# Two-layer model: convolution, gated feed-forward, differential attention, top-two expert mixture

A Trainium2 kernel in Tile, and a series of changes to it. Each change is traced through the code, then its result is given.

The kernel carries 256 tokens, in two blocks of 128 partitions, through a convolution mixer with a gated feed-forward layer, then through differential attention with eight experts of which each token uses two. A `Stream` object loads weight units into eight `raw` buffers and splits each into a high and a low F32R part, and the Tensor engine accumulates three products per weight tile in PSUM banks. The Vector engine does most elementwise work, including `rsqrt`, which refines a bit-level guess twice, while the Scalar engine does activations and copies, and the GpSimd queue issues the gain loads. Waits are derived from the reads and writes of each tile, and a tile of a tag gets a slot at its first write once an earlier tile has released one. Each expert handles its first 128 tokens in the main loop, and a loop under `tc.If(flag > P)` handles any beyond that.

## The inputs

The reference program's inputs, by name, type and shape:

~~~text
x: float32 [1, 256, 1024]
positions: int32 [1, 256]
norm_mix: float32 [2, 1024]
norm_ffn: float32 [2, 1024]
conv_in: float32 [1, 1024, 3072]
conv_w: float32 [1, 3, 1024]
conv_out: float32 [1, 1024, 1024]
attn_in: float32 [1, 1024, 3072]
q_norm: float32 [1, 64]
k_norm: float32 [1, 64]
lam_q1: float32 [1, 64]
lam_k1: float32 [1, 64]
lam_q2: float32 [1, 64]
lam_k2: float32 [1, 64]
subln: float32 [1, 128]
attn_out: float32 [1, 1024, 1024]
ffn_w1: float32 [1, 1024, 2816]
ffn_w3: float32 [1, 1024, 2816]
ffn_w2: float32 [1, 2816, 1024]
router: float32 [1, 1024, 8]
moe_w1: float32 [1, 8, 1024, 3584]
moe_w3: float32 [1, 8, 1024, 3584]
moe_w2: float32 [1, 8, 3584, 1024]
~~~

## The kernel

This version passes the check below.

~~~python
import math
from contextlib import ExitStack
import numpy as np
import concourse.bass as bass
import concourse.tile as tile
from concourse import mybir
from concourse.bass import ds
from concourse._compat import with_exitstack
F32 = mybir.dt.float32
F32R = mybir.dt.float32r
I32 = mybir.dt.int32
BF16 = mybir.dt.bfloat16
AF = mybir.ActivationFunctionType
OP = mybir.AluOpType
AX = mybir.AxisListType
ET = mybir.EngineType
PSUM = bass.MemoryType.PSUM
P = 128
D = 1024
KD = D // P
NT = 256
NB = NT // P
DFF = 2816
KF = DFF // P
NE = 8
DFE = 3584
KE = DFE // P
NH = 8
HD = 64
ROT = 16
THETA = 500000.0
EPS = 1e-6
LAMBDA_INIT = 0.8 - 0.6 * math.exp(-0.3 * 1)
UNIT = 2048
HALF = UNIT // 2
RAW = 8
SPL = 3
GB = 4
def _round12(v):
    m, e = math.frexp(v)
    return math.ldexp(round(m * 4096.0), e - 12)
def _turn_parts(n):
    from fractions import Fraction
    pi = Fraction(3141592653589793238462643383279502884197169399375105820974944592307816406286,
                  10 ** 75)
    c = 1 / (2 * pi)
    out = []
    for _ in range(n):
        v = _round12(float(c))
        out.append(v)
        c -= Fraction(v)
    return out
@with_exitstack
def kernel_body(ctx: ExitStack, tc: tile.TileContext, x_in, positions, norm_mix, norm_ffn, conv_in,
                       conv_w, conv_out, attn_in, q_norm, k_norm, lam_q1, lam_k1, lam_q2, lam_k2, subln,
                       attn_out, ffn_w1, ffn_w3, ffn_w2, router, moe_w1, moe_w3, moe_w2, out):
    nc = tc.nc
    V, S, T = nc.vector, nc.scalar, nc.tensor
    const = ctx.enter_context(tc.tile_pool(name="const", bufs=1))
    small = ctx.enter_context(tc.tile_pool(name="small", bufs=2))
    rawp = ctx.enter_context(tc.tile_pool(name="raw", bufs=RAW))
    splp = ctx.enter_context(tc.tile_pool(name="spl", bufs=2 * SPL))
    work = ctx.enter_context(tc.tile_pool(name="work", bufs=2))
    psum = ctx.enter_context(tc.tile_pool(name="psum", bufs=4, space=PSUM))
    def mm_bank(name="mm"):
        return psum.tile([P, 512], F32, name=name, tag="mm", bufs=4)
    def yd_bank(name="yd"):
        return psum.tile([P, 512], F32, name=name, tag="yd", bufs=2)
    def tp_bank(name="tp"):
        return psum.tile([P, 512], F32, name=name, tag="tp", bufs=2)
    def tok(b):
        return slice(b * P, (b + 1) * P)
    def bcast(ap, off, n):
        return bass.AP(tensor=ap.tensor, offset=ap.offset + off, ap=[[0, P], [1, n]])
    def split(hi, lo, src):
        S.activation(hi, src, AF.Copy)
        V.tensor_tensor(lo, src, hi.bitcast(F32), op=OP.subtract)
    class Stream:
        def __init__(self, units):
            self.units = units
            self.raw = {}
            self.spl = {}
            self.nd = 0
            self.ns = 0
            self.done = 0
        def dma_to(self, j):
            while self.nd <= min(j, len(self.units) - 1):
                src, nk, nf = self.units[self.nd]
                r = rawp.tile([P, UNIT], F32, name="raw", tag="raw")
                nc.sync.dma_start(r[:, :nk * nf].rearrange("p (k f) -> p k f", k=nk), src)
                self.raw[self.nd] = r
                self.nd += 1
        def split_to(self, j):
            while self.ns <= min(j, len(self.units) - 1):
                i = self.ns
                self.dma_to(i)
                _, nk, nf = self.units[i]
                n = nk * nf // 2
                r = self.raw.pop(i)
                parts = []
                for h in range(2):
                    hi = splp.tile([P, HALF], F32R, name="whi", tag="whi")
                    lo = splp.tile([P, HALF], F32R, name="wlo", tag="wlo")
                    split(hi[:, :n], lo[:, :n], r[:, h * n:(h + 1) * n])
                    parts.append([t[:, :n].rearrange("p (k f) -> p k f", k=nk // 2) for t in (hi, lo)])
                self.spl[i] = parts
                self.ns += 1
                self.dma_to(i + RAW)
        def get(self, i):
            self.split_to(i)
            return self.spl[i]
        def release(self, ahead=SPL):
            self.spl.pop(self.done)
            self.done += 1
            self.split_to(self.done - 1 + ahead)
    def cols(w, c0, cw, k0, nk):
        return (w[k0 * P:(k0 + nk) * P, c0:c0 + cw].rearrange("(k p) f -> p k f", p=P), nk, cw)
    def down_units(w, k0, k1):
        return [cols(w, 0, D, k, 2) for k in range(k0, k1, 2)]
    ci, co = conv_in[0], conv_out[0]
    f1, f3, f2 = ffn_w1[0], ffn_w3[0], ffn_w2[0]
    ai, ao = attn_in[0], attn_out[0]
    units = []
    for j in range(4):
        for part in (1, 2, 0):
            units.append(cols(ci, part * D + j * 256, 256, 0, KD))
    units += down_units(co, 0, KD)
    FCH = [(c0, min(512, DFF - c0)) for c0 in range(0, DFF, 512)]
    FPARTS = [(0, 3), (3, len(FCH))]
    for n0, n1 in FPARTS:
        for c0, cw in FCH[n0:n1]:
            nk = min(KD, UNIT // cw)
            for w in (f1, f3):
                for k0 in range(0, KD, nk):
                    units.append(cols(w, c0, cw, k0, nk))
        units += down_units(f2, 4 * n0, min(4 * n1, KF))
    for c0 in (0, 1024, 2048, 512, 1536, 2560):
        for k0 in (0, 4):
            units.append(cols(ai, c0, 512, k0, 4))
    units += down_units(ao, 0, KD)
    ECH = DFE // 512
    def expert_units(w1, w3, w2):
        us = []
        for n in range(ECH):
            for w in (w1, w3):
                for k0 in (0, 4):
                    us.append(cols(w, n * 512, 512, k0, 4))
            if n >= 1:
                us += down_units(w2, 4 * n - 4, 4 * n)
        return us + down_units(w2, KE - 4, KE)
    for e in range(NE):
        units += expert_units(moe_w1[0, e], moe_w3[0, e], moe_w2[0, e])
    st = Stream(units)
    x = const.tile([P, NB, D], F32)
    xf = x_in.rearrange("o (b p) d -> (o b) p d", p=P)
    outf = out.rearrange("o (b p) d -> (o b) p d", p=P)
    gains = {}
    def load_gain(key, ap, row):
        g = work.tile([P, D], F32, name="gain", tag="gain", bufs=1)
        nc.gpsimd.dma_start(g, bcast(ap, row * D, D))
        gains[key] = g
    phases = ctx.enter_context(ExitStack())
    hp = phases.enter_context(tc.tile_pool(name="hp", bufs=1))
    ph1 = ctx.enter_context(ExitStack())
    p1 = ph1.enter_context(tc.tile_pool(name="p1", bufs=1))
    jp = p1.tile([P, P], I32)
    nc.gpsimd.iota(jp, pattern=[[1, P]], base=0, channel_multiplier=-1)
    ident = const.tile([P, P], F32)
    V.tensor_scalar(ident, jp, 0.0, None, op0=OP.is_equal)
    nc.sync.dma_start(x[:, 0, :], xf[0])
    nc.sync.dma_start(x[:, 1, :], xf[1])
    load_gain("conv", norm_mix, 0)
    st.dma_to(0)
    rows = p1.tile([24, P], F32)
    nc.sync.dma_start(rows, conv_w.rearrange("o l (k p) -> (o l k) p", p=P))
    posi = p1.tile([P, NB], I32)
    nc.sync.dma_start(posi, positions.rearrange("o (b p) -> p (o b)", p=P))
    rows2 = p1.tile([3 + KD, P], F32)
    for c in range(2):
        nc.sync.dma_start(rows2[0:1, c * HD:(c + 1) * HD], q_norm)
        nc.sync.dma_start(rows2[1:2, c * HD:(c + 1) * HD], k_norm)
    nc.sync.dma_start(rows2[2:3, :], subln)
    nc.sync.dma_start(rows2[3:3 + KD, :], norm_ffn[1:2].rearrange("l (k p) -> (l k) p", p=P))
    grot = p1.tile([P, 2, ROT], F32)
    lams = p1.tile([P, 4, HD], F32)
    nc.sync.dma_start(grot[:, 0, :], bcast(q_norm, 0, ROT))
    nc.sync.dma_start(grot[:, 1, :], bcast(k_norm, 0, ROT))
    for i, a in enumerate((lam_q1, lam_k1, lam_q2, lam_k2)):
        nc.sync.dma_start(lams[:, i, :], bcast(a, 0, HD))
    rsb = p1.tile([P, KD, NE], F32)
    nc.sync.dma_start(rsb, router[0].rearrange("(k p) e -> p k e", p=P))
    st.dma_to(RAW - 1)
    warm = const.tile([P, 1], F32)
    V.memset(warm, 0.0)
    S.activation(warm, warm, AF.Silu)
    slot1 = const.tile([P, P], F32)
    nc.gpsimd.iota(slot1, pattern=[[1, P]], base=1, channel_multiplier=0, allow_small_or_imprecise_dtypes=True)
    jme = p1.tile([P, NE, NE], F32)
    nc.gpsimd.iota(jme, pattern=[[-1, NE], [1, NE]], base=0, channel_multiplier=0,
                   allow_small_or_imprecise_dtypes=True)
    lower = const.tile([P, NE, NE], F32)
    tri = const.tile([P, P], BF16)
    ones = const.tile([P, P], BF16)
    def rsqrt(m, n):
        def t_(name, dt=F32):
            return small.tile([P, n], dt, name=name, tag=f"{name}{n}")
        yi = t_("ry", I32)
        V.tensor_scalar(yi, m.bitcast(I32), -0.5, float(0x5f3759df), op0=OP.mult, op1=OP.add)
        y = yi.bitcast(F32)
        for _ in range(2):
            r = t_("rt")
            if n == 1:
                V.scalar_tensor_tensor(r, y, m, y, op0=OP.mult, op1=OP.mult)
            else:
                V.tensor_tensor(r, y, m, op=OP.mult)
                V.tensor_tensor(r, r, y, op=OP.mult)
            p = t_("rp")
            V.tensor_scalar(p, r, 0.375, -1.25, op0=OP.mult, op1=OP.add)
            q = t_("rq")
            V.tensor_tensor(q, p, r, op=OP.mult)
            y2 = t_("rz")
            V.scalar_tensor_tensor(y2, q, 1.875, y, op0=OP.add, op1=OP.mult)
            y = y2
        return y
    ys = {}
    def mean_square(b, y):
        ss = small.tile([P, 2], F32, name="ss", tag="ss")
        for i in range(2):
            c = slice(i * 512, (i + 1) * 512)
            S.activation(y[:, c], x[:, b, c], AF.Square, scale=D ** -0.5, accum_out=ss[:, i:i + 1])
        m = small.tile([P, 1], F32, name="ms", tag="ms")
        V.tensor_scalar(m, ss[:, 0:1], ss[:, 1:2], EPS, op0=OP.add, op1=OP.add)
        return m
    def norm_pre(b, key):
        y = work.tile([P, D], F32, name="y", tag="y")
        rstd = rsqrt(mean_square(b, y), 1)
        for i in range(2):
            c = slice(i * 512, (i + 1) * 512)
            V.scalar_tensor_tensor(y[:, c], x[:, b, c], rstd, gains[key][:, c], op0=OP.mult, op1=OP.mult)
        ys[b] = y
        return rstd
    def transpose4(src, c0=0):
        tp = tp_bank()
        for c in range(4):
            T.transpose(tp[:, c * P:(c + 1) * P], src[:, (c0 + c) * P:(c0 + c + 1) * P], ident)
        return tp.rearrange("p (c t) -> p c t", c=4)
    def norm_T(b, hh, hl):
        for q in range(2):
            c = slice(4 * q, 4 * q + 4)
            split(hh[:, c, tok(b)], hl[:, c, tok(b)], transpose4(ys[b], 4 * q))
    def proj(outs, xt, w, tsl, first, last):
        cw = w[0][0].shape[2] // len(outs)
        nk = w[0][0].shape[1]
        for h, (hi, lo) in enumerate(w):
            for kk in range(nk):
                xh, xl, c = xt(h * nk + kk)
                a, l = xh[:, c, tsl], xl[:, c, tsl]
                for i, o in enumerate(outs):
                    T.matmul(o, lhsT=a, rhs=hi[:, kk, i * cw:(i + 1) * cw], start=first and h + kk == 0, stop=False)
                for i, o in enumerate(outs):
                    T.matmul(o, lhsT=a, rhs=lo[:, kk, i * cw:(i + 1) * cw], start=False, stop=False)
                for i, o in enumerate(outs):
                    T.matmul(o, lhsT=l, rhs=hi[:, kk, i * cw:(i + 1) * cw], start=False,
                             stop=last and h == 1 and kk == nk - 1)
    def whole(xh, xl, k0=0):
        return lambda k: (xh, xl, k0 + k)
    def chunked(tiles, k0):
        return lambda k: (*tiles[(k0 + k) // 4], (k0 + k) % 4)
    def order(n, lead_in, lead_out):
        lead_out = min(lead_out, n - lead_in)
        seq = []
        for i0, i1, step in ((0, lead_in, lead_in), (lead_in, n - lead_out, 1), (n - lead_out, n, lead_out)):
            for i in range(i0, i1, max(step, 1)):
                for b in range(NB):
                    seq += [(b, j) for j in range(i, i + step)]
        return seq
    def add_x(b, banks):
        for i, bank in enumerate(banks):
            V.tensor_tensor(x[:, b, i * 512:(i + 1) * 512], bank, x[:, b, i * 512:(i + 1) * 512], op=OP.add)
    class Down:
        def __init__(self, u0, nu, xt):
            self.u0, self.nu, self.xt = u0, nu, xt
            self.banks = {}
        def step(self, b, i):
            if i == 0:
                f = yd_bank if b == 0 else mm_bank
                self.banks[b] = [f("yd0"), f("yd1")]
            proj(self.banks[b], self.xt(2 * i), st.get(self.u0 + i), tok(b), i == 0, i == self.nu - 1)
            if i == self.nu - 1:
                add_x(b, self.banks[b])
            if b == NB - 1:
                st.release()
    def hpair():
        return (hp.tile([P, KD, NT], F32R, name="hh", tag="hh"), hp.tile([P, KD, NT], F32R, name="hl", tag="hl"))
    later = prepare_attention(dict(nc=nc, V=V, S=S, T=T, const=const, p1=p1, posi=posi, grot=grot, lams=lams, rows2=rows2,
                                   ident=ident, tp_bank=tp_bank, rsb=rsb, jme=jme, lower=lower, jp=jp, tri=tri,
                                   ones=ones), got := {})
    def spare(n):
        for _ in range(n):
            next(later, None)
    with ph1:
        hh, hl = hpair()
        for b in range(NB):
            norm_pre(b, "conv")
        for b in range(NB):
            norm_T(b, hh, hl)
        st.split_to(SPL - 1)
        load_gain("ffn", norm_ffn, 0)
        tpc = tp_bank()
        T.transpose(tpc[:, 0:24], rows, ident[:24, :24])
        cw_col = const.tile([P, 24], F32)
        V.tensor_copy(cw_col, tpc[:, 0:24])
        def gtile():
            return (p1.tile([P, 4, NT], F32R, name="gh", tag="gh", bufs=GB),
                    p1.tile([P, 4, NT], F32R, name="gl", tag="gl", bufs=GB))
        def cproj(u):
            parts = st.get(u)
            bank = mm_bank()
            for m in range(2):
                o = bank[:, m * NT:(m + 1) * NT]
                for k in range(KD):
                    hi, lo = parts[k // 4]
                    w = hi[:, k % 4, m * P:(m + 1) * P]
                    T.matmul(o, lhsT=w, rhs=hh[:, k, :], start=k == 0, stop=False)
                    T.matmul(o, lhsT=w, rhs=hl[:, k, :], start=False, stop=False)
                    T.matmul(o, lhsT=lo[:, k % 4, m * P:(m + 1) * P], rhs=hh[:, k, :], start=False,
                             stop=k == KD - 1)
            st.release()
            return bank
        zt = {}
        for j in range(4):
            pc = cproj(3 * j)
            csb = work.tile([P, 512], F32, name="csb", tag="w0")
            S.activation(csb, pc, AF.Copy)
            spare(2)
            pv = cproj(3 * j + 1)
            u = p1.tile([P, 2, NT + 2], F32, name="u", tag="u")
            V.memset(u[:, :, 0:1], 0.0)
            V.memset(u[:, :, NT + 1:NT + 2], 0.0)
            V.tensor_tensor(u[:, :, 1:NT + 1], pv.rearrange("p (m t) -> p m t", m=2),
                            csb.rearrange("p (m t) -> p m t", m=2), op=OP.mult)
            cv = work.tile([P, 2, NT], F32, name="cv", tag="w1")
            for m in range(2):
                wc = [cw_col[:, jj * 8 + 2 * j + m:jj * 8 + 2 * j + m + 1] for jj in range(3)]
                V.tensor_scalar(cv[:, m, :], u[:, m, 0:NT], wc[0], None, op0=OP.mult)
                for jj in (1, 2):
                    V.scalar_tensor_tensor(cv[:, m, :], u[:, m, jj:jj + NT], wc[jj], cv[:, m, :],
                                           op0=OP.mult, op1=OP.add)
            spare(2)
            pb = cproj(3 * j + 2)
            z = work.tile([P, 2, NT], F32, name="z", tag="w0")
            V.tensor_tensor(z, pb.rearrange("p (m t) -> p m t", m=2), cv, op=OP.mult)
            if j % 2 == 0:
                zt[j // 2] = gtile()
            c = slice(2 * (j % 2), 2 * (j % 2) + 2)
            split(zt[j // 2][0][:, c, :], zt[j // 2][1][:, c, :], z)
            spare(2)
        u0 = 12
        def finish(dn, seq, key, nxt, hh, hl):
            for n, (b, i) in enumerate(seq):
                dn.step(b, i)
                if i == dn.nu - 1:
                    norm_pre(b, key)
                    if b == 0:
                        norm_T(0, hh, hl)
                    else:
                        load_gain(*nxt)
        hh, hl = hpair()
        finish(Down(u0, 4, lambda k0: chunked(zt, k0)), order(4, 1, 3), "ffn", ("attn", norm_mix, 1), hh, hl)
        u0 += 4
        for part, (n0, n1) in enumerate(FPARTS):
            seq = []
            for n in range(n0, n1):
                nk = min(KD, UNIT // FCH[n][1])
                seq += [(n, which, k0, nk) for which in (1, 3) for k0 in range(0, KD, nk)]
            hb, s1b, gt = {}, {}, {}
            def ffn_unit(b, i):
                n, which, k0, nk = seq[i]
                cw = FCH[n][1]
                if k0 == 0:
                    hb[b] = mm_bank(f"h{which}")
                o = hb[b][:, :cw]
                proj([o], whole(hh, hl, k0), st.get(u0 + i), tok(b), k0 == 0, k0 + nk == KD)
                if b == NB - 1:
                    st.release()
                if k0 + nk < KD:
                    return
                if which == 1:
                    s1b[b] = work.tile([P, 512], F32, name="s1", tag="w0")
                    S.activation(s1b[b][:, :cw], o, AF.Silu)
                    return
                g = work.tile([P, 512], F32, name="g", tag="w1")
                V.tensor_tensor(g[:, :cw], o, s1b[b][:, :cw], op=OP.mult)
                m = cw // P
                tp = tp_bank()
                for c in range(m):
                    T.transpose(tp[:, c * P:(c + 1) * P], g[:, c * P:(c + 1) * P], ident)
                if n not in gt:
                    gt[n] = gtile()
                split(gt[n][0][:, :m, tok(b)], gt[n][1][:, :m, tok(b)],
                      tp[:, :cw].rearrange("p (c t) -> p c t", c=m))
            for j, (b, i) in enumerate(order(len(seq), SPL if part == 0 else 0, 0)):
                if part == 0 and j == 2:
                    norm_T(1, hh, hl)
                ffn_unit(b, i)
                spare(1)
            u0 += len(seq)
            k0, k1 = 4 * n0, min(4 * n1, KF)
            nu = (k1 - k0) // 2
            dn = Down(u0, nu, lambda k, k0=k0, gt=gt: chunked(gt, k0 + k))
            if part == 0:
                for b, i in order(nu, 0, 0):
                    dn.step(b, i)
                    spare(2)
            else:
                hh, hl = hpair()
                finish(dn, order(nu, 0, SPL), "attn", ("moe", norm_ffn, 1), hh, hl)
            u0 += nu
        spare(1000)
    rope_q, rope_k, gcol2, neglam, gsub, rg = got["all"]
    with ExitStack() as ph:
        p2 = ph.enter_context(tc.tile_pool(name="p2", bufs=1))
        qT = p2.tile([P, NH, NT], F32, name="qT")
        kz = p2.tile([P, NH, 2, NT], F32, name="kz", tag="kz")
        V.memset(kz[0:HD, :, 1, :], 0.0)
        V.memset(kz[HD:P, :, 0, :], 0.0)
        vt = {}
        qkb, qkn, ssd = {}, {}, {}
        qkv = [("q", 0), ("k", 0), ("v", 0), ("q", 1), ("k", 1), ("v", 1)]
        def qk_unit(b, i):
            name, j = qkv[i // 2]
            if i % 2 == 0:
                qkb[b, name, j] = mm_bank("qkv")
            bank = qkb[b, name, j]
            proj([bank], whole(hh, hl, 4 * (i % 2)), st.get(u0 + i), tok(b), i % 2 == 0, i % 2 == 1)
            if b == NB - 1:
                st.release()
            if i % 2 == 0:
                return
            if name == "v":
                if j == 0:
                    vt[b] = work.tile([P, D], F32, name="vt", tag="y")
                S.activation(vt[b][:, j * 512:(j + 1) * 512], bank, AF.Copy)
                return
            if (name, b) == ("q", 0):
                ssd[j] = small.tile([P, 32], F32, name="ss32", tag="ss32")
            t = p2.tile([P, 8, HD], F32, name="qkn", tag="t2k", bufs=6)
            S.activation(t.rearrange("p a d -> p (a d)"), bank, AF.Copy)
            sq = work.tile([P, 8, HD], F32, name="sq", tag="w0")
            S.activation(sq.rearrange("p a d -> p (a d)"), bank, AF.Square, scale=HD ** -0.5)
            o = 16 * b + (0 if name == "q" else 8)
            V.tensor_reduce(ssd[j][:, o:o + 8], sq, axis=AX.X, op=OP.add)
            qkn[b, name, j] = t
        def qk_norm(j):
            m = small.tile([P, 32], F32, name="m32", tag="m32")
            V.tensor_scalar(m, ssd[j], EPS, None, op0=OP.add)
            rstd = rsqrt(m, 32)
            H = ROT // 2
            for b in range(NB):
                for nm, o, (c, s) in (("q", 16 * b, rope_q), ("k", 16 * b + 8, rope_k)):
                    t = qkn[b, nm, j]
                    V.tensor_tensor(t, t, rstd[:, o:o + 8].unsqueeze(2).to_broadcast([P, 8, HD]), op=OP.mult)
                    r = p2.tile([P, 8, ROT], F32, name="rot", tag="rot")
                    rs = p2.tile([P, 8, ROT], F32, name="rots", tag="rots")
                    V.tensor_tensor(r, t[:, :, 0:ROT], c[:, b, None, :].to_broadcast([P, 8, ROT]), op=OP.mult)
                    V.tensor_tensor(rs[:, :, 0:H], t[:, :, H:ROT], s[:, b, None, 0:H].to_broadcast([P, 8, H]),
                                    op=OP.mult)
                    V.tensor_tensor(rs[:, :, H:ROT], t[:, :, 0:H], s[:, b, None, H:ROT].to_broadcast([P, 8, H]),
                                    op=OP.mult)
                    V.tensor_tensor(t[:, :, 0:ROT], r, rs, op=OP.add)
        def qk_T(b, j):
            h = slice(4 * j, 4 * j + 4)
            tv = transpose4(qkn.pop((b, "q", j)).rearrange("p a d -> p (a d)"))
            S.activation(qT[:, h, tok(b)], tv, AF.Copy, scale=gcol2[:, 0:1])
            tv = transpose4(qkn.pop((b, "k", j)).rearrange("p a d -> p (a d)"))
            for c in range(2):
                r = slice(c * HD, (c + 1) * HD)
                S.activation(kz[r, h, c, tok(b)], tv[r], AF.Copy, scale=gcol2[r, 1:2])
        steps = [(b, h) for h0 in (0, 4) for b in range(NB) for h in range(h0, h0 + 4)]
        av, pr, an, osb, oss = {}, {}, {}, {}, {}
        def scores(i):
            b, h = steps[i]
            sc = mm_bank("sc")
            T.matmul(sc, lhsT=qT[:, h, tok(b)], rhs=kz[:, h].rearrange("p c k -> p (c k)"), start=True, stop=True)
            s3 = sc.rearrange("p (c k) -> p c k", c=2)
            nmx = small.tile([P, 2], F32, name="nmx", tag="nmx")
            V.tensor_reduce(nmx, s3, axis=AX.X, op=OP.max, negate=True)
            p = p2.tile([P, 2, NT], F32, name="p", tag="t2k", bufs=6)
            sm = small.tile([P, 2], F32, name="sm", tag="sm", bufs=4)
            for c in range(2):
                S.activation(p[:, c, :], s3[:, c, :], AF.Exp, bias=nmx[:, c:c + 1], accum_out=sm[:, c:c + 1])
            pr[i] = (p, sm)
        def weigh(i):
            p, sm = pr.pop(i)
            r = small.tile([P, 2], F32, name="r", tag="r", bufs=4)
            V.reciprocal(r, sm)
            w = small.tile([P, 1], F32, name="w", tag="w")
            V.scalar_tensor_tensor(w, r[:, 1:2], sm[:, 0:1], neglam, op0=OP.mult, op1=OP.mult)
            a = p2.tile([P, NT], F32, name="a", tag="a", bufs=2)
            V.scalar_tensor_tensor(a, p[:, 1, :], w, p[:, 0, :], op0=OP.mult, op1=OP.add)
            an[i] = (a, r)
        def weights_T(i):
            a, r = an.pop(i)
            tp = tp_bank()
            for kb in range(NB):
                T.transpose(tp[:, kb * P:(kb + 1) * P], a[:, kb * P:(kb + 1) * P], ident)
            aT = p2.tile([P, NT], F32, name="aT", tag="aT", bufs=2)
            S.activation(aT, tp[:, :NT], AF.Copy)
            av[i] = (aT, r, tp)
        def attend(i):
            b, h = steps[i]
            aT, r, tp = av.pop(i)
            o = tp[:, NT:2 * NT]
            for kb in range(NB):
                T.matmul(o[:, :P], lhsT=aT[:, kb * P:(kb + 1) * P], rhs=vt[kb][:, h * P:(h + 1) * P],
                         start=kb == 0, stop=kb == NB - 1)
            q, c = b, h // 4
            if h % 4 == 0:
                osb[b, c] = work.tile([P, 4, P], F32, name="osb", tag="w1")
                oss[b, c] = small.tile([P, 4], F32, name="os", tag="os")
            ob = osb[b, c]
            S.activation(ob[:, h % 4, :], o[:, :P], AF.Copy, scale=r[:, 0:1])
            S.activation(o[:, P:2 * P], ob[:, h % 4, :], AF.Square, accum_out=oss[b, c][:, h % 4:h % 4 + 1])
            if h % 4 == 3:
                m = small.tile([P, 4], F32, name="m4", tag="m4")
                V.tensor_scalar(m, oss[b, c], 1.0 / P, EPS, op0=OP.mult, op1=OP.add)
                rstd = rsqrt(m, 4)
                V.tensor_tensor(ob, ob, rstd.unsqueeze(2).to_broadcast([P, 4, P]), op=OP.mult)
        def o_T(b, q):
            tv = transpose4(osb.pop((b, q)).rearrange("p c e -> p (c e)"))
            o = oh[:, 4 * q:4 * q + 4, tok(b)]
            S.activation(o, tv, AF.Copy, scale=gsub)
            V.scalar_tensor_tensor(ol[:, 4 * q:4 * q + 4, tok(b)], tv, gsub, o.bitcast(F32), op0=OP.mult,
                                   op1=OP.subtract)
        def step(i):
            weights_T(i)
            if i + 1 < 16:
                weigh(i + 1)
            for n in ((8, 9) if i == 6 else (i + 3,)):
                if n < 16 and (i >= 6 or n < 8):
                    scores(n)
            if i >= 1:
                attend(i - 1)
        for j, (b, i) in enumerate(order(6, SPL, 0)):
            if j == 2:
                norm_T(1, hh, hl)
            qk_unit(b, i)
            if (b, i) == (1, 3):
                qk_norm(0)
        qk_unit(0, 6)
        qk_unit(1, 6)
        qk_T(0, 0)
        qk_T(1, 0)
        scores(0)
        scores(1)
        weigh(0)
        scores(2)
        for j, (b, i) in enumerate(order(5, 0, 0)):
            qk_unit(b, i + 7)
            if (b, i + 7) == (1, 9):
                qk_norm(1)
            if 1 <= j < 7:
                step(j - 1)
        u0 += 12
        oh, ol = hpair()
        o_T(0, 0)
        qk_T(0, 1)
        qk_T(1, 1)
        down = Down(u0, 4, lambda k0: whole(oh, ol, k0))
        for i in range(6, 16):
            step(i)
            if i == 9:
                o_T(1, 0)
            if i == 13:
                o_T(0, 1)
        attend(15)
        for i in range(3):
            down.step(0, i)
        down.step(1, 0)
        down.step(0, 3)
        o_T(1, 1)
        rstds = {}
        xt = p2.tile([P, NH, 2, NT], F32, name="xt", tag="kz").rearrange("p h c k -> p (h c k)")
        logit = const.tile([P, NB, NE], F32, name="logit")
        sel1 = const.tile([P, NB, NE], F32, name="sel1")
        sel = const.tile([P, NB, NE], BF16, name="sel")
        def route_block(b):
            lg = tp_bank("lg")
            for q in range(2):
                o = (b * KD + 4 * q) * P
                S.activation(xt[:, o:o + 512].rearrange("p (c t) -> p c t", c=4),
                             transpose4(x[:, b, :], 4 * q), AF.Copy)
            for k in range(KD):
                o = (b * KD + k) * P
                T.matmul(lg[:, :NE], lhsT=xt[:, o:o + P], rhs=rg[:, k, :], start=k == 0, stop=k == KD - 1)
            V.tensor_copy(logit[:, b, :], lg[:, :NE])
            lj = logit[:, b, None, :].to_broadcast([P, NE, NE])
            le = logit[:, b, :].unsqueeze(2).to_broadcast([P, NE, NE])
            gt = small.tile([P, NE, NE], F32, name="gt", tag="gt", bufs=2)
            eq = small.tile([P, NE, NE], F32, name="eq", tag="eq", bufs=2)
            V.tensor_tensor(eq, lj, le, op=OP.is_equal)
            V.tensor_tensor(gt, lj, le, op=OP.is_gt)
            V.tensor_tensor(eq, eq, lower, op=OP.mult)
            V.tensor_tensor(gt, gt, eq, op=OP.add)
            rank = small.tile([P, NE], F32, name="rank", tag="rank", bufs=2)
            V.tensor_reduce(rank, gt, axis=AX.X, op=OP.add)
            V.tensor_scalar(sel[:, b, :], rank, 1.5, None, op0=OP.is_lt)
            V.tensor_scalar(sel1[:, b, :], rank, 0.5, None, op0=OP.is_lt)
        rstds[0] = norm_pre(0, "moe")
        route_block(0)
        for i in range(1, 4):
            down.step(1, i)
        rstds[1] = norm_pre(1, "moe")
        route_block(1)
        u0 += 4
    phases.close()
    p3 = ctx.enter_context(tc.tile_pool(name="p3", bufs=1))
    hm = ys
    def bc(t):
        return t.unsqueeze(2).to_broadcast([P, NB, NE])
    def small2(name):
        return p3.tile([P, NB], F32, name=name)
    def small8(name):
        return p3.tile([P, NB, NE], F32, name=name)
    pp = tp_bank("pos")
    T.matmul(pp[:, 0:NE], lhsT=tri, rhs=sel[:, 0, :], start=True, stop=True)
    T.matmul(pp[:, NE:2 * NE], lhsT=ones, rhs=sel[:, 0, :], start=True, stop=False)
    T.matmul(pp[:, NE:2 * NE], lhsT=tri, rhs=sel[:, 1, :], start=False, stop=True)
    posm = small8("posm")
    V.scalar_tensor_tensor(posm, pp[:, :2 * NE].rearrange("p (b e) -> p b e", b=NB), 1.0, sel, op0=OP.add,
                           op1=OP.mult)
    def one_hot(e, slots):
        pe = p3.tile([P, NB, P], F32, name="pe", tag="pe", bufs=2)
        for b in range(NB):
            V.tensor_scalar(pe[:, b, :], slots, posm[:, b, e:e + 1], None, op0=OP.is_equal)
        return pe
    def gather(pe):
        xh = p3.tile([P, KD, P], F32R, name="xh", tag="xh", bufs=2)
        xl = p3.tile([P, KD, P], F32R, name="xl", tag="xl", bufs=2)
        for q in range(2):
            tp = tp_bank()
            for c in range(4):
                k = 4 * q + c
                for b in range(NB):
                    T.matmul(tp[:, c * P:(c + 1) * P], lhsT=hm[b][:, k * P:(k + 1) * P], rhs=pe[:, b, :],
                             start=b == 0, stop=b == NB - 1)
            split(xh[:, 4 * q:4 * q + 4, :], xl[:, 4 * q:4 * q + 4, :], tp.rearrange("p (c t) -> p c t", c=4))
        return xh, xl
    comb = small8("comb")
    def gates():
        m1, m2 = small2("m1"), small2("m2")
        V.tensor_reduce(m1, logit, axis=AX.X, op=OP.max)
        rest = small8("rest")
        V.scalar_tensor_tensor(rest, sel1, -3.0e38, logit, op0=OP.mult, op1=OP.add)
        V.tensor_reduce(m2, rest, axis=AX.X, op=OP.max)
        dm = small2("dm")
        V.tensor_tensor(dm, m2, m1, op=OP.subtract)
        e2 = small2("e2")
        for b in range(NB):
            S.activation(e2[:, b:b + 1], dm[:, b:b + 1], AF.Exp, scale=rstds[b])
        g1 = small2("g1")
        V.tensor_scalar(g1, e2, 1.0, None, op0=OP.add)
        V.reciprocal(g1, g1)
        g2 = small2("g2")
        V.tensor_tensor(g2, e2, g1, op=OP.mult)
        sel2 = small8("sel2")
        V.tensor_tensor(sel2, sel, sel1, op=OP.subtract)
        V.tensor_tensor(comb, sel1, bc(g1), op=OP.mult)
        V.tensor_tensor(sel2, sel2, bc(g2), op=OP.mult)
        V.tensor_tensor(comb, comb, sel2, op=OP.add)
    cmaxi = p3.tile([P, 1], I32, name="cmaxi")
    def count_max():
        cn = tp_bank("cnt")
        for b in range(NB):
            T.matmul(cn[:, :NE], lhsT=ones, rhs=sel[:, b, :], start=b == 0, stop=b == NB - 1)
        cmax = p3.tile([P, 1], F32, name="cmax")
        V.tensor_reduce(cmax, cn[:, :NE], axis=AX.X, op=OP.max)
        V.tensor_copy(cmaxi, cmax)
    def route_back(pe, e):
        tp = tp_bank()
        for b in range(NB):
            T.transpose(tp[:, b * P:(b + 1) * P], pe[:, b, :], ident)
        for b in range(NB):
            T.matmul(tp[:, NB * P:NB * P + 1], lhsT=pe[:, b, :], rhs=comb[:, b, e:e + 1], start=b == 0,
                     stop=b == NB - 1)
        pT = p3.tile([P, NT], F32R, name="pT", tag="pT", bufs=2)
        S.activation(pT, tp[:, :NT], AF.Copy)
        gate = p3.tile([P, 1], F32, name="gate", tag="gate", bufs=2)
        V.tensor_copy(gate, tp[:, NT:NT + 1])
        return pT, gate
    def expert(s, u0, xh, xl, hooks=()):
        hooks = dict(hooks)
        full = slice(0, P)
        gt = {}
        u = u0
        yb = []
        def after():
            s.release()
            if u - u0 in hooks:
                hooks[u - u0]()
        def down(n):
            nonlocal u
            if n == 0:
                yb.extend([yd_bank("y0"), yd_bank("y1")])
            for i in range(2):
                proj(yb, chunked(gt, 4 * n + 2 * i), s.get(u), full, n + i == 0, (n, i) == (ECH - 1, 1))
                u += 1
                after()
        for n in range(ECH):
            h1, h3 = mm_bank("h1"), mm_bank("h3")
            for which, bank in ((1, h1), (3, h3)):
                for half in range(2):
                    proj([bank], whole(xh, xl, 4 * half), s.get(u), full, half == 0, half == 1)
                    u += 1
                    if which == 1 and half == 1:
                        s1 = work.tile([P, 512], F32, name="s1", tag="w0")
                        S.activation(s1, h1, AF.Silu)
                    if which == 3 and half == 1:
                        g = work.tile([P, 512], F32, name="g", tag="w1")
                        V.tensor_tensor(g, h3, s1, op=OP.mult)
                        gt[n] = (p3.tile([P, 4, P], F32R, name="gh3", tag="gh", bufs=3),
                                 p3.tile([P, 4, P], F32R, name="gl3", tag="gl", bufs=3))
                        split(*gt[n], transpose4(g))
                    after()
            if n >= 1:
                down(n - 1)
        down(ECH - 1)
        return u, yb
    def scale_y(yb, gate):
        yh = p3.tile([P, D], F32R, name="yh", tag="yh")
        yl = p3.tile([P, D], F32R, name="yl", tag="yl")
        for i in range(2):
            c = slice(i * 512, (i + 1) * 512)
            S.activation(yh[:, c], yb[i], AF.Copy, scale=gate)
            V.scalar_tensor_tensor(yl[:, c], yb[i], gate, yh[:, c].bitcast(F32), op0=OP.mult, op1=OP.subtract)
        return yh, yl
    def scatter(pT, yh, yl, b, bank_of=yd_bank, store=False):
        for i in range(2):
            c = slice(i * 512, (i + 1) * 512)
            bank = bank_of("sct")
            T.matmul(bank, lhsT=pT[:, tok(b)], rhs=yh[:, c], start=True, stop=False)
            T.matmul(bank, lhsT=pT[:, tok(b)], rhs=yl[:, c], start=False, stop=True)
            V.tensor_tensor(x[:, b, c], bank, x[:, b, c], op=OP.add)
            if store:
                nc.sync.dma_start(outf[b][:, c], x[:, b, c])
    pe = one_hot(0, slot1)
    xh, xl = gather(pe)
    last = None
    for e in range(NE):
        box = {}
        def back(b, last=last):
            if last is not None:
                scatter(*last, b)
        def early(e=e):
            if e == 0:
                gates()
                count_max()
        def hot(e=e, pe=pe):
            box["back"] = route_back(pe, e)
            if e + 1 < NE:
                box["pe"] = one_hot(e + 1, slot1)
        def ahead(e=e):
            if e + 1 < NE:
                box["x"] = gather(box["pe"])
        u0, yb = expert(st, u0, xh, xl, {1: early, 2: lambda: back(0), 4: lambda: back(1), 30: hot, 33: ahead})
        pT, gate = box["back"]
        yh, yl = scale_y(yb, gate)
        last = (pT, yh, yl)
        if e + 1 < NE:
            pe, (xh, xl) = box["pe"], box["x"]
    for b in range(NB):
        scatter(*last, b, mm_bank, store=True)
    flag = nc.values_load(cmaxi[0:1, 0:1], min_val=0, max_val=NT)
    with tc.If(flag > P):
        slots = p3.tile([P, P], F32, name="slots2")
        V.tensor_scalar(slots, slot1, float(P), None, op0=OP.add)
        with tc.For_i(0, NE, 1) as ei:
            w1e = moe_w1[0, ds(ei, 1)].rearrange("o k f -> (o k) f")
            w3e = moe_w3[0, ds(ei, 1)].rearrange("o k f -> (o k) f")
            w2e = moe_w2[0, ds(ei, 1)].rearrange("o k f -> (o k) f")
            s2 = Stream(expert_units(w1e, w3e, w2e))
            pe2 = one_hot(0, slots)
            xh2, xl2 = gather(pe2)
            pT2, gate2 = route_back(pe2, 0)
            _, yb2 = expert(s2, 0, xh2, xl2)
            yh2, yl2 = scale_y(yb2, gate2)
            for b in range(NB):
                scatter(pT2, yh2, yl2, b)
            for t in (posm, comb):
                sh = p3.tile([P, NB, NE], F32, name="sh", tag="sh")
                V.tensor_copy(sh, t)
                V.tensor_copy(t[:, :, 0:NE - 1], sh[:, :, 1:NE])
        for b in range(NB):
            nc.sync.dma_start(outf[b], x[:, b, :])
def prepare_attention(g, got):
    nc, V, S, T = g["nc"], g["V"], g["S"], g["T"]
    rsb, jme, lower, jp, tri, ones = (g[n] for n in ("rsb", "jme", "lower", "jp", "tri", "ones"))
    p1, const, posi, grot, lams, rows2 = g["p1"], g["const"], g["posi"], g["grot"], g["lams"], g["rows2"]
    H = ROT // 2
    freq = p1.tile([P, H], F32, name="freq")
    for i in range(H):
        V.memset(freq[:, i:i + 1], float(np.float32(THETA ** (-2 * i / ROT))))
    yield
    posf = p1.tile([P, NB], F32, name="posf")
    V.tensor_copy(posf, posi)
    yield
    def t16(name):
        return p1.tile([P, NB, H], F32, name=name)
    ang = t16("ang")
    V.tensor_tensor(ang, posf.unsqueeze(2).to_broadcast([P, NB, H]),
                    freq[:, None, :].to_broadcast([P, NB, H]), op=OP.mult)
    yield
    a1r = p1.tile([P, NB, H], F32R, name="a1r")
    V.tensor_copy(a1r, ang)
    yield
    a1 = a1r.bitcast(F32)
    a2 = t16("a2")
    V.tensor_tensor(a2, ang, a1, op=OP.subtract)
    turns = t16("turns")
    V.memset(turns, 0.0)
    yield
    it = p1.tile([P, NB, H], I32, name="it")
    ft, r = t16("ft"), t16("r")
    def whole(t):
        V.tensor_copy(it, t)
        yield
        V.tensor_copy(ft, it)
        yield
        V.tensor_tensor(t, t, ft, op=OP.subtract)
        yield
    for c in _turn_parts(6):
        for a in (a1, a2):
            V.tensor_scalar(r, a, c, None, op0=OP.mult)
            yield
            yield from whole(r)
            V.tensor_tensor(turns, turns, r, op=OP.add)
            yield
    yield from whole(turns)
    def wrap(t):
        V.tensor_scalar(ft, t, 0.5, None, op0=OP.is_gt)
        yield
        V.tensor_tensor(t, t, ft, op=OP.subtract)
        yield
        V.tensor_scalar(ft, t, -0.5, None, op0=OP.is_lt)
        yield
        V.tensor_tensor(t, t, ft, op=OP.add)
        yield
    yield from wrap(turns)
    ct = t16("ct")
    V.tensor_scalar(ct, turns, 0.25, None, op0=OP.add)
    yield
    yield from wrap(ct)
    sin, cos = t16("sin"), t16("cos")
    S.activation(sin, turns, AF.Sin, scale=2 * math.pi)
    S.activation(cos, ct, AF.Sin, scale=2 * math.pi)
    yield
    yield
    tabs = []
    for i in range(2):
        c = const.tile([P, NB, ROT], F32, name=f"cos{i}")
        s = const.tile([P, NB, ROT], F32, name=f"sin{i}")
        ga = grot[:, i, None, 0:H].to_broadcast([P, NB, H])
        gb = grot[:, i, None, H:ROT].to_broadcast([P, NB, H])
        V.tensor_tensor(c[:, :, 0:H], cos, ga, op=OP.mult)
        V.tensor_tensor(c[:, :, H:ROT], cos, gb, op=OP.mult)
        V.scalar_tensor_tensor(s[:, :, 0:H], sin, -1.0, gb, op0=OP.mult, op1=OP.mult)
        V.tensor_tensor(s[:, :, H:ROT], sin, ga, op=OP.mult)
        tabs.append((c, s))
        yield
    V.memset(rows2[0:2, 0:ROT], 1.0)
    V.memset(rows2[0:2, HD:HD + ROT], 1.0)
    V.tensor_scalar(rows2[0:1, :], rows2[0:1, :], HD ** -0.5, None, op0=OP.mult)
    yield
    tp = g["tp_bank"]()
    R = rows2.shape[0]
    T.transpose(tp[:, 0:R], rows2, g["ident"][:R, :R])
    gcol2 = const.tile([P, R], F32, name="gcol2")
    V.tensor_copy(gcol2, tp[:, 0:R])
    yield
    rg = const.tile([P, KD, NE], F32, name="rg")
    V.tensor_tensor(rg, rsb, gcol2[:, 3:R].unsqueeze(2).to_broadcast([P, KD, NE]), op=OP.mult)
    yield
    V.tensor_scalar(lower, jme, 0.0, None, op0=OP.is_lt)
    yield
    V.tensor_scalar(tri, jp, 0.0, None, op0=OP.is_gt)
    yield
    V.memset(ones, 1.0)
    yield
    gsub = const.tile([P, 1], F32, name="gsub")
    V.tensor_scalar(gsub, gcol2[:, 2:3], 1.0 - LAMBDA_INIT, None, op0=OP.mult)
    yield
    lj = p1.tile([P, HD], F32, name="lj")
    ls = p1.tile([P, 2], F32, name="ls")
    for i in range(2):
        V.scalar_tensor_tensor(lj, lams[:, 2 * i, :], 1.0, lams[:, 2 * i + 1, :], op0=OP.mult, op1=OP.mult,
                               accum_out=ls[:, i:i + 1])
        yield
    le = p1.tile([P, 2], F32, name="le")
    S.activation(le, ls, AF.Exp)
    neglam = const.tile([P, 1], F32, name="neglam")
    V.tensor_tensor(neglam, le[:, 1:2], le[:, 0:1], op=OP.subtract)
    yield
    V.tensor_scalar(neglam, neglam, -LAMBDA_INIT, None, op0=OP.add)
    got["all"] = (tabs[0], tabs[1], gcol2, neglam, gsub, rg)
    yield
_INS = ['x', 'positions', 'norm_mix', 'norm_ffn', 'conv_in', 'conv_w', 'conv_out', 'attn_in', 'q_norm', 'k_norm',
        'lam_q1', 'lam_k1', 'lam_q2', 'lam_k2', 'subln', 'attn_out', 'ffn_w1', 'ffn_w3', 'ffn_w2', 'router',
        'moe_w1', 'moe_w3', 'moe_w2']
_OUTS = [((1, 256, 1024), 'float32')]
def kernel(**inputs):
    import concourse.bacc as _bacc
    import concourse.tile as _tile
    from concourse import mybir as _mybir
    from concourse.bass_utils import run_bass_kernel_spmd as _run
    nc = _bacc.Bacc("TRN2", target_bir_lowering=False, num_devices=1)
    arrays, args = {}, []
    for name in _INS:
        a = np.ascontiguousarray(inputs[name])
        arrays[f"in_{name}_dram"] = a
        args.append(nc.dram_tensor(f"in_{name}_dram", a.shape, _mybir.dt.from_np(a.dtype), kind="ExternalInput").ap())
    for i, (shape, dtype) in enumerate(_OUTS):
        dt = _mybir.dt.from_np(np.dtype(dtype))
        args.append(nc.dram_tensor(f"out_{i}_dram", shape, dt, kind="ExternalOutput").ap())
    with _tile.TileContext(nc) as tc:
        kernel_body(tc, *args)
    r = _run(nc, [arrays], core_ids=[0])
    return r.results[0]["out_0_dram"]
~~~

## The check

Each version is built for the chip and then run in the instruction-level simulator with its race detector on. The run must end, and the outputs must be finite and agree with the reference within bounds. A version can fail by a data race (a PSUM bank conflict among them), a semaphore race, a deadlock, NaN or inf, wrong values, a read of memory that it has not written, or a refusal by the build. The simulator fills memory that was never written with NaN and refuses most reads of bytes that still belong to an earlier tile. Tile gives a tile its slot at its first write; tiles of one tag take their slots in the order in which the code first writes them, while other ready work may be reordered; a deadlock over slots is found when the kernel is built.

## Change 1, to the kernel above

~~~diff
--- before.py
+++ after.py
@@ -201,7 +201,7 @@
     lower = const.tile([P, NE, NE], F32)
     tri = const.tile([P, P], BF16)
     ones = const.tile([P, P], BF16)
-    def rsqrt(m, n):
+    def rsqrt(m, n, V=V):
         def t_(name, dt=F32):
             return small.tile([P, n], dt, name=name, tag=f"{name}{n}")
         yi = t_("ry", I32)
@@ -219,7 +219,10 @@
             q = t_("rq")
             V.tensor_tensor(q, p, r, op=OP.mult)
             y2 = t_("rz")
-            V.scalar_tensor_tensor(y2, q, 1.875, y, op0=OP.add, op1=OP.mult)
+            if n == 1:
+                V.tensor_scalar(y2, q, 1.875, y, op0=OP.add, op1=OP.mult)
+            else:
+                V.scalar_tensor_tensor(y2, q, 1.875, y, op0=OP.add, op1=OP.mult)
             y = y2
         return y
     ys = {}
@@ -229,11 +232,11 @@
             c = slice(i * 512, (i + 1) * 512)
             S.activation(y[:, c], x[:, b, c], AF.Square, scale=D ** -0.5, accum_out=ss[:, i:i + 1])
         m = small.tile([P, 1], F32, name="ms", tag="ms")
-        V.tensor_scalar(m, ss[:, 0:1], ss[:, 1:2], EPS, op0=OP.add, op1=OP.add)
+        nc.gpsimd.tensor_scalar(m, ss[:, 0:1], ss[:, 1:2], EPS, op0=OP.add, op1=OP.add)
         return m
     def norm_pre(b, key):
         y = work.tile([P, D], F32, name="y", tag="y")
-        rstd = rsqrt(mean_square(b, y), 1)
+        rstd = rsqrt(mean_square(b, y), 1, nc.gpsimd)
         for i in range(2):
             c = slice(i * 512, (i + 1) * 512)
             V.scalar_tensor_tensor(y[:, c], x[:, b, c], rstd, gains[key][:, c], op0=OP.mult, op1=OP.mult)
@@ -536,8 +539,8 @@
             weights_T(i)
             if i + 1 < 16:
                 weigh(i + 1)
-            for n in ((8, 9) if i == 6 else (i + 3,)):
-                if n < 16 and (i >= 6 or n < 8):
+            for n in (i + 2,):
+                if n < 16:
                     scores(n)
             if i >= 1:
                 attend(i - 1)
@@ -554,7 +557,6 @@
         scores(0)
         scores(1)
         weigh(0)
-        scores(2)
         for j, (b, i) in enumerate(order(5, 0, 0)):
             qk_unit(b, i + 7)
             if (b, i + 7) == (1, 9):
~~~

The change runs the mean-square sum and `norm_pre`'s `rsqrt` on `nc.gpsimd`, writes the `n == 1` `y2` with `tensor_scalar`, and computes scores two steps ahead without the early `scores(2)`. Two things are to be checked: whether `pr` holds entry `i + 1` whenever `weigh(i + 1)` runs, and whether `nc.gpsimd` accepts every instruction that `rsqrt` issues for `n == 1`.

`scores(n)` stores `pr[n]`, and `weigh(n)` pops it. Before the loop the code calls `scores(0)`, `scores(1)` and `weigh(0)`. `step(i)` runs `weigh(i + 1)` and after it `scores(i + 2)`, so `pr[i + 1]` comes from `step(i - 1)`, or from `scores(1)` when `i` is 0. At `i` = 14 and 15 the test `if n < 16` skips the call. Every pop finds its entry.

`rsqrt` now has a parameter `V`, and `norm_pre` passes `nc.gpsimd` with `n` = 1. Through that name the function issues a `tensor_scalar` for `yi` and then, in the first pass of its loop, `V.scalar_tensor_tensor(r, y, m, y, op0=OP.mult, op1=OP.mult)`. The diff rewrote the `n == 1` form of `y2` and left this line alone. A `scalar_tensor_tensor` takes two tensor operands besides its scalar and belongs to the Vector engine alone, yet the parameter sends it to GpSimd. `norm_pre(b, "conv")` with `b` = 0 is traced before any attention code, so the build stops at `r`.

Verdict: the build refuses it.

Result: the version was refused by the build.

~~~text
ValueError: I-146: Engine Pool is invalid for TensorScalarPtr instruction. Must be DVE. A scalar_tensor_tensor runs only on the Vector engine (DVE), and the compiler refuses the program. Use nc.vector.scalar_tensor_tensor
  line 927, in kernel: kernel_body(tc, *args)
  line 307, in kernel_body: norm_pre(b, "conv")
  line 239, in norm_pre: rstd = rsqrt(mean_square(b, y), 1, nc.gpsimd)
  line 213, in rsqrt: V.scalar_tensor_tensor(r, y, m, y, op0=OP.mult, op1=OP.mult)
~~~

## Change 2, to the kernel above

~~~diff
--- before.py
+++ after.py
@@ -201,7 +201,7 @@
     lower = const.tile([P, NE, NE], F32)
     tri = const.tile([P, P], BF16)
     ones = const.tile([P, P], BF16)
-    def rsqrt(m, n):
+    def rsqrt(m, n, V=V):
         def t_(name, dt=F32):
             return small.tile([P, n], dt, name=name, tag=f"{name}{n}")
         yi = t_("ry", I32)
@@ -219,7 +219,10 @@
             q = t_("rq")
             V.tensor_tensor(q, p, r, op=OP.mult)
             y2 = t_("rz")
-            V.scalar_tensor_tensor(y2, q, 1.875, y, op0=OP.add, op1=OP.mult)
+            if n == 1:
+                V.tensor_scalar(y2, q, 1.875, y, op0=OP.add, op1=OP.mult)
+            else:
+                V.scalar_tensor_tensor(y2, q, 1.875, y, op0=OP.add, op1=OP.mult)
             y = y2
         return y
     ys = {}
@@ -233,7 +236,7 @@
         return m
     def norm_pre(b, key):
         y = work.tile([P, D], F32, name="y", tag="y")
-        rstd = rsqrt(mean_square(b, y), 1)
+        rstd = rsqrt(mean_square(b, y), 1, nc.gpsimd)
         for i in range(2):
             c = slice(i * 512, (i + 1) * 512)
             V.scalar_tensor_tensor(y[:, c], x[:, b, c], rstd, gains[key][:, c], op0=OP.mult, op1=OP.mult)
@@ -536,8 +539,8 @@
             weights_T(i)
             if i + 1 < 16:
                 weigh(i + 1)
-            for n in ((8, 9) if i == 6 else (i + 3,)):
-                if n < 16 and (i >= 6 or n < 8):
+            for n in (i + 2,):
+                if n < 16:
                     scores(n)
             if i >= 1:
                 attend(i - 1)
~~~

The change runs `norm_pre`'s `rsqrt` on `nc.gpsimd`, writes the `n == 1` `y2` with `tensor_scalar`, and has `step(i)` call `scores(i + 2)` while the early `scores(2)` stays. Two things are to be checked: whether `nc.gpsimd` accepts every instruction that `rsqrt` issues for `n == 1`, and whether the `t2k` and `sm` slots suffice when `scores(2)` is called twice.

`norm_pre` calls `rsqrt(mean_square(b, y), 1, nc.gpsimd)`, and inside `rsqrt` the parameter `V` hides the Vector handle. With `n` = 1 the order is `tensor_scalar` for `yi`, `scalar_tensor_tensor` for `r`, `tensor_scalar` for `p`, `tensor_tensor` for `q`, and the rewritten `tensor_scalar` for `y2`. The second one, `V.scalar_tensor_tensor(r, y, m, y, op0=OP.mult, op1=OP.mult)`, is an instruction that only the Vector engine has, and here it is addressed to GpSimd. `norm_pre(b, "conv")` reaches it first.

`scores(2)` stands before the loop and runs again in `step(0)`, which stores a new pair over `pr[2]`. The first `p` and `sm` then have no reader and release their slots once their Exp writes finish. At that point `t2k` holds two `qkn` tiles of `j` = 1, `p` of step 1 and the two copies for step 2, which is five of six slots, and `sm` holds three of four. The slots suffice and the values repeat, but the build has already stopped at `r`.

Verdict: the build refuses it.

Result: the version was refused by the build.

~~~text
ValueError: I-146: Engine Pool is invalid for TensorScalarPtr instruction. Must be DVE. A scalar_tensor_tensor runs only on the Vector engine (DVE), and the compiler refuses the program. Use nc.vector.scalar_tensor_tensor
  line 928, in kernel: kernel_body(tc, *args)
  line 307, in kernel_body: norm_pre(b, "conv")
  line 239, in norm_pre: rstd = rsqrt(mean_square(b, y), 1, nc.gpsimd)
  line 213, in rsqrt: V.scalar_tensor_tensor(r, y, m, y, op0=OP.mult, op1=OP.mult)
~~~

## Change 3, to the kernel above

~~~diff
--- before.py
+++ after.py
@@ -201,7 +201,7 @@
     lower = const.tile([P, NE, NE], F32)
     tri = const.tile([P, P], BF16)
     ones = const.tile([P, P], BF16)
-    def rsqrt(m, n):
+    def rsqrt(m, n, V=V):
         def t_(name, dt=F32):
             return small.tile([P, n], dt, name=name, tag=f"{name}{n}")
         yi = t_("ry", I32)
@@ -210,7 +210,7 @@
         for _ in range(2):
             r = t_("rt")
             if n == 1:
-                V.scalar_tensor_tensor(r, y, m, y, op0=OP.mult, op1=OP.mult)
+                V.tensor_scalar(r, y, m, y, op0=OP.mult, op1=OP.mult)
             else:
                 V.tensor_tensor(r, y, m, op=OP.mult)
                 V.tensor_tensor(r, r, y, op=OP.mult)
@@ -219,7 +219,10 @@
             q = t_("rq")
             V.tensor_tensor(q, p, r, op=OP.mult)
             y2 = t_("rz")
-            V.scalar_tensor_tensor(y2, q, 1.875, y, op0=OP.add, op1=OP.mult)
+            if n == 1:
+                V.tensor_scalar(y2, q, 1.875, y, op0=OP.add, op1=OP.mult)
+            else:
+                V.scalar_tensor_tensor(y2, q, 1.875, y, op0=OP.add, op1=OP.mult)
             y = y2
         return y
     ys = {}
@@ -229,11 +232,11 @@
             c = slice(i * 512, (i + 1) * 512)
             S.activation(y[:, c], x[:, b, c], AF.Square, scale=D ** -0.5, accum_out=ss[:, i:i + 1])
         m = small.tile([P, 1], F32, name="ms", tag="ms")
-        V.tensor_scalar(m, ss[:, 0:1], ss[:, 1:2], EPS, op0=OP.add, op1=OP.add)
+        nc.gpsimd.tensor_scalar(m, ss[:, 0:1], ss[:, 1:2], EPS, op0=OP.add, op1=OP.add)
         return m
     def norm_pre(b, key):
         y = work.tile([P, D], F32, name="y", tag="y")
-        rstd = rsqrt(mean_square(b, y), 1)
+        rstd = rsqrt(mean_square(b, y), 1, nc.gpsimd)
         for i in range(2):
             c = slice(i * 512, (i + 1) * 512)
             V.scalar_tensor_tensor(y[:, c], x[:, b, c], rstd, gains[key][:, c], op0=OP.mult, op1=OP.mult)
@@ -256,11 +259,11 @@
                 xh, xl, c = xt(h * nk + kk)
                 a, l = xh[:, c, tsl], xl[:, c, tsl]
                 for i, o in enumerate(outs):
-                    T.matmul(o, lhsT=a, rhs=hi[:, kk, i * cw:(i + 1) * cw], start=first and h + kk == 0, stop=False)
+                    T.matmul(o, lhsT=a, rhs=hi[:, kk, c0 + i * cw:c0 + (i + 1) * cw], start=first and h + kk == 0, stop=False)
                 for i, o in enumerate(outs):
-                    T.matmul(o, lhsT=a, rhs=lo[:, kk, i * cw:(i + 1) * cw], start=False, stop=False)
+                    T.matmul(o, lhsT=a, rhs=lo[:, kk, c0 + i * cw:c0 + (i + 1) * cw], start=False, stop=False)
                 for i, o in enumerate(outs):
-                    T.matmul(o, lhsT=l, rhs=hi[:, kk, i * cw:(i + 1) * cw], start=False,
+                    T.matmul(o, lhsT=l, rhs=hi[:, kk, c0 + i * cw:c0 + (i + 1) * cw], start=False,
                              stop=last and h == 1 and kk == nk - 1)
     def whole(xh, xl, k0=0):
         return lambda k: (xh, xl, k0 + k)
@@ -274,8 +277,9 @@
                 for b in range(NB):
                     seq += [(b, j) for j in range(i, i + step)]
         return seq
-    def add_x(b, banks):
-        for i, bank in enumerate(banks):
+    def add_x(b, banks, halves=(0, 1)):
+        for i in halves:
+            bank = banks[i]
             V.tensor_tensor(x[:, b, i * 512:(i + 1) * 512], bank, x[:, b, i * 512:(i + 1) * 512], op=OP.add)
     class Down:
         def __init__(self, u0, nu, xt):
@@ -536,8 +540,8 @@
             weights_T(i)
             if i + 1 < 16:
                 weigh(i + 1)
-            for n in ((8, 9) if i == 6 else (i + 3,)):
-                if n < 16 and (i >= 6 or n < 8):
+            for n in (i + 2,):
+                if n < 16:
                     scores(n)
             if i >= 1:
                 attend(i - 1)
@@ -554,7 +558,6 @@
         scores(0)
         scores(1)
         weigh(0)
-        scores(2)
         for j, (b, i) in enumerate(order(5, 0, 0)):
             qk_unit(b, i + 7)
             if (b, i + 7) == (1, 9):
~~~

The change moves `norm_pre`'s `rsqrt` and the mean-square sum to `nc.gpsimd` as `tensor_scalar` forms, shortens the scores lookahead, adds `halves` to `add_x`, and offsets `proj`'s weight columns by `c0`. Two things are to be checked: whether the `c0` that `proj` sees keeps each `rhs` slice inside `hi` and `lo`, and whether each `scores(n)` runs before `weigh(n)`.

Inside `proj` no parameter and no assignment binds `c0`, so the name resolves to the variable of `kernel_body`. The last line to bind it there is `for c0 in (0, 1024, 2048, 512, 1536, 2560):`, which leaves 2560 before any projection is traced. The first `proj` call comes from `dn.step(b, i)` on the convolution output, because `cproj` issues its own matmuls. `down_units` gives units of two row blocks by 1024 columns, and `split_to` halves each into views of shape 128 by 1 by 1024. With two banks in `outs`, `cw` is 512, so `i` = 0 asks `hi` for columns 2560 to 3071, and its last column is 1023.

For the attention, `scores(0)` and `scores(1)` precede `weigh(0)`, and `step(i)` calls `weigh(i + 1)` after the `scores(i + 1)` call, so that place holds. `add_x` with its default `halves` visits both banks as before the edit. The build gets to neither: the first matmul of the first `proj` call names columns that its operand does not have.

Verdict: the build refuses it.

Result: the version was refused by the build.

~~~text
IndexError: slice (Some(2560), Some(3072), None) for dimension 2 is out of range [0, 1024] for [128, 1, 1024]
  line 373, in kernel_body: finish(Down(u0, 4, lambda k0: chunked(zt, k0)), order(4, 1, 3), "ffn", ("attn", norm_mix, 1), hh, hl)
  line 365, in finish: dn.step(b, i)
  line 292, in step: proj(self.banks[b], self.xt(2 * i), st.get(self.u0 + i), tok(b), i == 0, i == self.nu - 1)
  line 262, in proj: T.matmul(o, lhsT=a, rhs=hi[:, kk, c0 + i * cw:c0 + (i + 1) * cw], start=first and h + kk == 0, stop=False)
~~~

## Change 4, to the kernel above

This one passes the check and is taken as given; later changes start from it.

~~~diff
--- before.py
+++ after.py
@@ -201,7 +201,7 @@
     lower = const.tile([P, NE, NE], F32)
     tri = const.tile([P, P], BF16)
     ones = const.tile([P, P], BF16)
-    def rsqrt(m, n):
+    def rsqrt(m, n, V=V):
         def t_(name, dt=F32):
             return small.tile([P, n], dt, name=name, tag=f"{name}{n}")
         yi = t_("ry", I32)
@@ -210,7 +210,7 @@
         for _ in range(2):
             r = t_("rt")
             if n == 1:
-                V.scalar_tensor_tensor(r, y, m, y, op0=OP.mult, op1=OP.mult)
+                V.tensor_scalar(r, y, m, y, op0=OP.mult, op1=OP.mult)
             else:
                 V.tensor_tensor(r, y, m, op=OP.mult)
                 V.tensor_tensor(r, r, y, op=OP.mult)
@@ -219,7 +219,10 @@
             q = t_("rq")
             V.tensor_tensor(q, p, r, op=OP.mult)
             y2 = t_("rz")
-            V.scalar_tensor_tensor(y2, q, 1.875, y, op0=OP.add, op1=OP.mult)
+            if n == 1:
+                V.tensor_scalar(y2, q, 1.875, y, op0=OP.add, op1=OP.mult)
+            else:
+                V.scalar_tensor_tensor(y2, q, 1.875, y, op0=OP.add, op1=OP.mult)
             y = y2
         return y
     ys = {}
@@ -229,11 +232,11 @@
             c = slice(i * 512, (i + 1) * 512)
             S.activation(y[:, c], x[:, b, c], AF.Square, scale=D ** -0.5, accum_out=ss[:, i:i + 1])
         m = small.tile([P, 1], F32, name="ms", tag="ms")
-        V.tensor_scalar(m, ss[:, 0:1], ss[:, 1:2], EPS, op0=OP.add, op1=OP.add)
+        nc.gpsimd.tensor_scalar(m, ss[:, 0:1], ss[:, 1:2], EPS, op0=OP.add, op1=OP.add)
         return m
     def norm_pre(b, key):
         y = work.tile([P, D], F32, name="y", tag="y")
-        rstd = rsqrt(mean_square(b, y), 1)
+        rstd = rsqrt(mean_square(b, y), 1, nc.gpsimd)
         for i in range(2):
             c = slice(i * 512, (i + 1) * 512)
             V.scalar_tensor_tensor(y[:, c], x[:, b, c], rstd, gains[key][:, c], op0=OP.mult, op1=OP.mult)
@@ -536,8 +539,8 @@
             weights_T(i)
             if i + 1 < 16:
                 weigh(i + 1)
-            for n in ((8, 9) if i == 6 else (i + 3,)):
-                if n < 16 and (i >= 6 or n < 8):
+            for n in (i + 2,):
+                if n < 16:
                     scores(n)
             if i >= 1:
                 attend(i - 1)
@@ -554,7 +557,6 @@
         scores(0)
         scores(1)
         weigh(0)
-        scores(2)
         for j, (b, i) in enumerate(order(5, 0, 0)):
             qk_unit(b, i + 7)
             if (b, i + 7) == (1, 9):
~~~

## Change 5, on top of change 4

~~~diff
--- before.py
+++ after.py
@@ -425,8 +425,8 @@
         p2 = ph.enter_context(tc.tile_pool(name="p2", bufs=1))
         qT = p2.tile([P, NH, NT], F32, name="qT")
         kz = p2.tile([P, NH, 2, NT], F32, name="kz", tag="kz")
-        V.memset(kz[0:HD, :, 1, :], 0.0)
-        V.memset(kz[HD:P, :, 0, :], 0.0)
+        nc.gpsimd.memset(kz[0:HD, :, 1, :], 0.0)
+        nc.gpsimd.memset(kz[HD:P, :, 0, :], 0.0)
         vt = {}
         qkb, qkn, ssd = {}, {}, {}
         qkv = [("q", 0), ("k", 0), ("v", 0), ("q", 1), ("k", 1), ("v", 1)]
~~~

The change moves the two memsets that zero the unused halves of `kz` from the Vector engine to `nc.gpsimd`. Two things are to be checked: whether both zeroed halves of `kz` are complete before the matmul in `scores` reads them, and whether the memsets, `load_gain` and `norm_pre`'s `rsqrt` can share the `nc.gpsimd` queue without a cyclic wait.

The memsets write `kz[0:HD, :, 1, :]`, partitions 0 to 63 of half 1, and `kz[HD:P, :, 0, :]`, partitions 64 to 127 of half 0. `qk_T` writes `kz[r, h, c, tok(b)]` with `r = slice(c * HD, (c + 1) * HD)`, exactly the complement. The Trainium skill's "GPSIMD Engine Reference" lists `memset` for this engine, and `kz` is in SBUF. The matmul in `scores` reads `kz[:, h]`, so it overlaps both memsets and waits for both.

On the queue, a memset waits for memory that earlier code used in `p1`. `load_gain` waits for readers of the previous gain, which need `rsqrt` results from earlier calls. One wait points forward: tag `rz1` has two slots, and in `norm_pre(1, "moe")` they hold `rstds[0]` and the first `y2`, so the last `y2` waits for the Exp in `gates` that reads `rstds[0]`. That Exp depends on `logit` and `sel1`, which `route_block` derives from `x`, so it needs no later GpSimd work and can be scheduled ahead. No circle closes.

Verdict: it passes the check.

Result: the version passed the check.

## Change 6, on top of change 4

~~~diff
--- before.py
+++ after.py
@@ -259,11 +259,11 @@
                 xh, xl, c = xt(h * nk + kk)
                 a, l = xh[:, c, tsl], xl[:, c, tsl]
                 for i, o in enumerate(outs):
-                    T.matmul(o, lhsT=a, rhs=hi[:, kk, i * cw:(i + 1) * cw], start=first and h + kk == 0, stop=False)
+                    T.matmul(o, lhsT=a, rhs=hi[:, kk, c0 + i * cw:c0 + (i + 1) * cw], start=first and h + kk == 0, stop=False)
                 for i, o in enumerate(outs):
-                    T.matmul(o, lhsT=a, rhs=lo[:, kk, i * cw:(i + 1) * cw], start=False, stop=False)
+                    T.matmul(o, lhsT=a, rhs=lo[:, kk, c0 + i * cw:c0 + (i + 1) * cw], start=False, stop=False)
                 for i, o in enumerate(outs):
-                    T.matmul(o, lhsT=l, rhs=hi[:, kk, i * cw:(i + 1) * cw], start=False,
+                    T.matmul(o, lhsT=l, rhs=hi[:, kk, c0 + i * cw:c0 + (i + 1) * cw], start=False,
                              stop=last and h == 1 and kk == nk - 1)
     def whole(xh, xl, k0=0):
         return lambda k: (xh, xl, k0 + k)
~~~

The change adds `c0` to both column bounds of the `hi` and `lo` slices that `proj` passes as `rhs` in its three matmuls. Two things are to be checked: whether the name `c0` inside `proj` resolves to a value that selects the intended columns of `hi` and `lo`, and whether every `rhs` slice has as many columns as the `o` it feeds.

`proj` takes `outs, xt, w, tsl, first, last` and binds `cw`, `nk` and its loop names; nothing in it binds `c0`. The name therefore resolves to `kernel_body`, where the unit list is built. There `for c0, cw in FCH[n0:n1]:` sets it, and then `for c0 in (0, 1024, 2048, 512, 1536, 2560):` leaves it at 2560. The `c0` of `cols` and of `transpose4` are parameters of those functions and do not reach `proj`.

The width of each slice is `c0 + (i + 1) * cw` less `c0 + i * cw`, which is `cw`, so the counts match `o` on paper. The columns are another matter. `cproj` does not use `proj`, so the first call is `dn.step(b, i)` in `finish`, on unit 12. That unit comes from `down_units`, and each half that `split_to` stores is 128 by 1 by 1024. Two banks give `cw` = 512, and `i` = 0 asks `hi` for columns 2560 to 3071. The operand ends at column 1023, so the first matmul in `proj` cannot be built.

Verdict: the build refuses it.

Result: the version was refused by the build.

~~~text
IndexError: slice (Some(2560), Some(3072), None) for dimension 2 is out of range [0, 1024] for [128, 1, 1024]
  line 372, in kernel_body: finish(Down(u0, 4, lambda k0: chunked(zt, k0)), order(4, 1, 3), "ffn", ("attn", norm_mix, 1), hh, hl)
  line 364, in finish: dn.step(b, i)
  line 291, in step: proj(self.banks[b], self.xt(2 * i), st.get(self.u0 + i), tok(b), i == 0, i == self.nu - 1)
  line 262, in proj: T.matmul(o, lhsT=a, rhs=hi[:, kk, c0 + i * cw:c0 + (i + 1) * cw], start=first and h + kk == 0, stop=False)
~~~
